# A change to a kernel

A Trainium2 kernel in Tile. Each change is traced through the code before it is run; then its result is given, and at the end why.

## The inputs

From the reference program:

~~~python
D_MODEL = 2048
BATCH = 1
SEQ = 512
DEPTH = 1
N_MIXERS = 3
GRID_W = 64
BRANCH_W = D_MODEL
NORM_EPS = 1e-6
POOL_WINDOWS = (2, 4, 8, 16)
N_POOL_GROUPS = 4
POOL_GROUP_DIM = BRANCH_W // N_POOL_GROUPS
GLA_HEADS = 4
GLA_KEY_W = D_MODEL // 2
GLA_VAL_W = BRANCH_W
GLA_DK = GLA_KEY_W // GLA_HEADS
GLA_DV = GLA_VAL_W // GLA_HEADS
GLA_LOWRANK = 16
GLA_TAU = 16.0
GLA_CHUNK = 64
ATTN_HEAD_DIM = 128
ATTN_HEADS = BRANCH_W // ATTN_HEAD_DIM
ATTN_KV_HEADS = 4
ATTN_GROUP = ATTN_HEADS // ATTN_KV_HEADS
ATTN_Q_W = ATTN_HEADS * ATTN_HEAD_DIM
ATTN_KV_W = ATTN_KV_HEADS * ATTN_HEAD_DIM
ATTN_BLOCK = 128
ROPE_AXIS_DIM = ATTN_HEAD_DIM // 2
ROPE_THETA = 10000.0
HEAD_DIM = 64
A_Q_HEADS = 12
A_KV_HEADS = 4
A_GROUP = A_Q_HEADS // A_KV_HEADS
WINDOW = 128
BLOCK = 128
B_HEADS = 12
C_HEADS = 4
C_HEAD_DIM = 128
MEM_TOKENS = 256
N_BRANCHES = 3
A_WIDTH = A_Q_HEADS * HEAD_DIM
A_KV_WIDTH = A_KV_HEADS * HEAD_DIM
B_WIDTH = B_HEADS * HEAD_DIM
C_WIDTH = C_HEADS * C_HEAD_DIM
def setup_inputs(seed=0):
    out = dict(first_inputs(seed))
    for name, value in second_inputs(seed + 1).items():
        if name != "x":
            out[name + "_2"] = value
    return out
def setup_inputs(seed=0):
    import zlib
    import numpy as np
    out = dict(_drawn_inputs(seed))
    spreads = {}
    factors = {'b_mod': 4.053,
     'pool_scale': 2.941,
     'norm_gain_2': 8.0,
     'mem_norm_gain_2': 8.0,
     'q_gain_a_2': 8.0,
     'k_gain_a_2': 8.0,
     'sinks_a_2': 200.0,
     'q_gain_b_2': 8.0,
     'k_gain_b_2': 8.0,
     'q_gain_c_2': 8.0,
     'k_gain_c_2': 8.0}
    for name, (base, spread) in spreads.items():
        noise = np.random.default_rng([zlib.crc32(name.encode()), seed]).standard_normal(out[name].shape)
        drawn = base * np.exp(spread * noise) if base else spread * noise
        out[name] = __import__('jax').numpy.asarray(drawn.astype(out[name].dtype))
    for name, factor in factors.items():
        out[name] = (out[name] * factor).astype(out[name].dtype)
    return out
~~~

## The kernel

This version passes the check below. Parts that the changes do not touch are left out, as marked.

~~~python
import numpy as np
from contextlib import ExitStack
import concourse.bass as bass
import concourse.tile as tile
from concourse import mybir
F32 = mybir.dt.float32
F32R = mybir.dt.float32r
AF = mybir.ActivationFunctionType
ALU = mybir.AluOpType
AX = mybir.AxisListType
PSUM = bass.MemoryType.PSUM
P = 128
D = 2048
T = 512
NT = T // P
NK = D // P
MEM = 256
EPS = 1e-6
NEG = -1e30
POOL_WINDOWS = (2, 4, 8, 16)
SLOPES = [float(v) for v in np.exp2(np.float32(-8.0) * np.arange(1, 13, dtype=np.float32) / np.float32(12))]
R_BMOD, R_C, R_PS, R_NG, R_MG, R_QA, R_KA, R_QB, R_KB, R_QC, R_KC = 0, 48, 64, 80, 96, 112, 113, 114, 115, 116, 117
NROWS = 118
QA, KA, VA, ZA, QB, KB, VB, ZB, FB, GL = 0, 768, 1024, 1280, 2048, 2816, 3584, 4352, 5120, 6156
class Stream:
    def __init__(self, nc, plan, raw, hl, bufs, ahead):
        self.nc, self.plan, self.hlp = nc, plan, hl
        self.raw, self.bufs, self.out = raw, bufs, 0
        self.ahead = ahead
        self.nd = self.ns = 0
        self.raws, self.ready, self.queue = {}, [], []
        self.gemv = None
    def _dma(self):
        pool, w, row0, kc, n, segs, key = self.plan[self.nd]
        raw = self.raw.tile([P, 1024], F32, tag="raw", name="raw")
        v = raw[:, : kc * n].rearrange("p (j n) -> p j n", n=n)
        for c0, m, d0 in segs:
            src = w[row0 : row0 + kc * P, c0 : c0 + m].rearrange("(j p) n -> p j n", p=P)
            self.nc.sync.dma_start(v[:, :, d0 : d0 + m], src)
        self.raws[self.nd] = v
        self.out += 1
        self.nd += 1
    def pump(self):
        while self.nd < len(self.plan) and self.out < self.bufs:
            self._dma()
    def _piece(self):
        if not self.queue:
            self.pump()
            if self.ns >= self.nd:
                return False
            pool, w, row0, kc, n, segs, key = self.plan[self.ns]
            v = self.raws.pop(self.ns)
            self.ns += 1
            if key is None:
                h = kc // 2
                self.queue = [(pool, v[:, :h, :], None, False), (pool, v[:, h:, :], None, True)]
            else:
                self.queue = [(pool, v, key, True)]
        pool, v, key, last = self.queue.pop(0)
        if key is None:
            kc, n = v.shape[1], v.shape[2]
            hi = self.hlp.tile([P, 512], F32R, tag="whi", name="whi")
            lo = self.hlp.tile([P, 512], F32R, tag="wlo", name="wlo")
            h3 = hi[:, : kc * n].rearrange("p (j n) -> p j n", n=n)
            l3 = lo[:, : kc * n].rearrange("p (j n) -> p j n", n=n)
            self.nc.scalar.copy(h3, v)
            self.nc.vector.tensor_tensor(out=l3, in0=v, in1=h3.bitcast(F32), op=ALU.subtract)
            self.ready.append((h3, l3))
        else:
            self.gemv(key, v)
        if last:
            self.out -= 1
            self.pump()
        return True
    def whole(self):
        self.pump()
        self.ns += 1
        return self.raws.pop(self.ns - 1)
    def done(self):
        self.out -= 1
        self.pump()
    def fill(self, n):
        while len(self.ready) < n and self._piece():
            pass
    def take(self, n=1):
        self.fill(n + self.ahead)
        r, self.ready = self.ready[:n], self.ready[n:]
        return r
def build(tc, nc, x, vecs, bgate, fg, sinks, bforget, w_mod, w_pin, w_grp, w_pout, mem, w_in, w_kv,
          w_ba, w_bb, w_bc, w_out, ident, tri, dmask, rel, csel, edge, out):
    es = ExitStack()
    with es:
        _build(es, tc, nc, x, vecs, bgate, fg, sinks, bforget, w_mod, w_pin, w_grp, w_pout, mem, w_in, w_kv,
               w_ba, w_bb, w_bc, w_out, ident, tri, dmask, rel, csel, edge, out)
def _build(es, tc, nc, x, vecs, bgate, fg, sinks, bforget, w_mod, w_pin, w_grp, w_pout, mem, w_in, w_kv,
           w_ba, w_bb, w_bc, w_out, ident, tri, dmask, rel, csel, edge, out):
    V, S, PE = nc.vector, nc.scalar, nc.tensor
    mult, add, sub, vmax, vmin = ALU.mult, ALU.add, ALU.subtract, ALU.max, ALU.min
    def r32(ap):
        return ap.bitcast(F32)
    plan = []
    def ent(w, kp, segs, n=512, kc=2, pool="S", key=None, row0=None):
        plan.append((pool, w, kp * kc * P if row0 is None else row0, kc, n, segs, key))
    for kp in range(8):
        for c in range(2):
            ent(w_kv, kp, [(512 * c, 512, 0)])
    for kp in range(8):
        ent(w_pin, kp, [(0, 512, 0)])
        ent(w_pin, kp, [(512, 384, 0)], n=384)
    shifts = [(k, c) for k in range(NK) for c in range(2)]
    def plan_shift(n):
        for k, c in shifts[:n]:
            ent(w_mod, 0, [(1024 * c, 1024, 0)], n=1024, kc=1, row0=k * P, key=("s", c, k))
        del shifts[:n]
    for r in range(2):
        ent(w_pin, 0, [(896, 128, 0)], n=128, kc=8, row0=1024 * r)
        plan_shift(2)
    def plan_group(w, segs, n=512, grp=None, gate=None, shift=0):
        for kp in range(8):
            if gate is not None:
                ent(w_mod, kp, [(4096 + 512 * gate, 512, 0)], key=("g", gate, kp))
            ent(w, kp, segs, n=n)
            plan_shift(shift)
            if grp is not None and kp in (3, 6):
                plan_grp(grp, kp == 6)
    def plan_grp(g, half):
        ent(w_grp, 0, [(0, 512, 0)], row0=512 * g + 256 * half)
    for g in (2, 3):
        plan_group(w_pin, [(512 * g, 512, 0)], grp=g - 2, shift=2)
    plan_grp(2, 0)
    plan_grp(2, 1)
    for g in range(4):
        plan_group(w_pin, [(2048 + 512 * g, 512, 0)], grp=3 if g == 0 else None)
    for cg in range(4):
        plan_group(w_pout, [(512 * cg, 512, 0)], gate=cg)
    CG = [(5120, 346), (5466, 346), (5812, 344)]
    for c0, n in CG:
        plan_group(w_in, [(c0, n, 0)], n=n)
    for a in range(2):
        plan_group(w_in, [(QA + 384 * a, 384, 0), (KA + 128 * a, 128, 384)])
        plan_group(w_in, [(VA + 128 * a, 128, 0), (ZA + 384 * a, 384, 128)])
    for b in range(3):
        plan_group(w_in, [(QB + 256 * b, 256, 0), (KB + 256 * b, 256, 256)])
        plan_group(w_in, [(VB + 256 * b, 256, 0), (ZB + 256 * b, 256, 256)])
    BR = [(w_ba, 0, 3), (w_bb, 6, 3), (w_bc, 12, 2)]
    def plan_branch(cg, i):
        w, _, npair = BR[i]
        for kp in range(npair):
            ent(w, kp, [(512 * cg, 512, 0)])
    for cg in range(4):
        for i in range(3):
            plan_group(w_in, [(GL + 2048 * i + 512 * cg, 512, 0)])
        for i in range(3):
            plan_branch(cg, i)
    for cg in range(4):
        plan_group(w_out, [(512 * cg, 512, 0)])
    mod_plan = [("G", w_mod, j2 * 256, 2, 512, [(2048 + 512 * q, 512, 0)], ("h", q, j2)) for q in range(4) for j2 in range(8)]
    base = es.enter_context(tc.tile_pool(name="base", bufs=1))
    rawp = es.enter_context(tc.tile_pool(name="rawp", bufs=3))
    hlp = es.enter_context(tc.tile_pool(name="hlp", bufs=4))
    psp = es.enter_context(tc.tile_pool(name="psp", bufs=1, space=PSUM))
    drp = es.enter_context(tc.tile_pool(name="drp", bufs=1, space=bass.MemoryType.DRAM))
    xg_d = drp.tile([T, D], F32, name="xg_d")
    idf = base.tile([P, P], F32, name="idf")
    cols = base.tile([P, NROWS], F32, name="cols")
    gains = base.tile([P, 4], F32, name="gains")
    ones = base.tile([P, P], F32, name="ones")
    csil = base.tile([P, NK], F32, name="csil")
    r12 = base.tile([P, NT], F32, name="r12")
    r1 = base.tile([P, NT], F32, name="r1")
    st2 = base.tile([P, 2, 4, NT], F32, name="st2")
    def bank(tag, name=None):
        return psp.tile([P, 512], F32, tag=tag, name=name or tag)
    st = Stream(nc, plan, rawp, hlp, 3, 2)
    lanes = [[], []]
    credit = [0.0, 0.0]
    def advance(lane=0):
        side = lanes[lane]
        while side:
            try:
                next(side[0][0])
                return
            except StopIteration:
                side.pop(0)
    def step():
        for lane, side in enumerate(lanes):
            if side:
                credit[lane] += side[0][1]
                while side and credit[lane] >= 1:
                    credit[lane] -= 1
                    advance(lane)
    def drain(lane=0):
        while lanes[lane]:
            advance(lane)
    def aside(gen, rate=1.0, lane=0):
        lanes[lane].append((gen, rate))
    def mm(ps, lhsT, rhs, start=False, stop=False):
        PE.matmul(ps, lhsT=lhsT, rhs=rhs, start=start, stop=stop)
    def mm3(ps, sh, sl, mh, ml, start, stop):
        mm(ps, sh, mh, start=start)
        mm(ps, sh, ml)
        mm(ps, sl, mh, stop=stop)
    def tile_steps(banks, k0, one, first, last, evac):
        if last:
            halves = st.take(2)
            hc = halves[0][0].shape[1]
            for b, ps in enumerate(banks):
                for i, (wh, wl) in enumerate(halves):
                    for j in range(hc):
                        one(ps, b, k0 + i * hc + j, wh[:, j, :], wl[:, j, :], first and i + j == 0, i == 1 and j == hc - 1)
                        if (j % 2 or j == hc - 1) and (i == 0 or j < hc - 1):
                            step()
                if evac is not None:
                    evac(b, ps)
                step()
        else:
            for i in range(2):
                ((wh, wl),) = st.take(1)
                hc = wh.shape[1]
                for b, ps in enumerate(banks):
                    for j in range(hc):
                        one(ps, b, k0 + i * hc + j, wh[:, j, :], wl[:, j, :], first and i + j == 0, False)
                    step()
    def chan_tile(banks, k0, ah, al, first, last, evac=None):
        def one(ps, b, k, wh, wl, start, stop):
            c = slice(b * P, (b + 1) * P)
            mm3(ps, wh[:, c], wl[:, c], ah[k], al[k], start, stop)
        tile_steps(banks, k0, one, first, last, evac)
    def tok_tile(banks, k0, ah, al, first, last, n=512, evac=None):
        def one(ps, b, k, wh, wl, start, stop):
            c = slice(b * P, (b + 1) * P)
            mm3(ps[:, :n], ah[k][:, c], al[k][:, c], wh[:, :n], wl[:, :n], start, stop)
        tile_steps(banks, k0, one, first, last, evac)
    def rsqrt(pool, y, ss, inv, n):
        a = pool.tile([P, n], F32, tag="rs_a", name="rs_a", bufs=2)
        t = pool.tile([P, n], F32, tag="rs_t", name="rs_t", bufs=2)
        V.tensor_scalar(out=a, in0=ss, scalar1=inv, scalar2=EPS, op0=mult, op1=add)
        S.activation(t, a, AF.Sqrt)
        V.reciprocal(y, t)
        V.tensor_tensor(out=t, in0=y, in1=y, op=mult)
        V.tensor_tensor(out=t, in0=t, in1=a, op=mult)
        V.tensor_scalar(out=t, in0=t, scalar1=-0.5, scalar2=1.5, op0=mult, op1=add)
        V.tensor_tensor(out=y, in0=y, in1=t, op=mult)
    M4 = ["m0", "m1", "m2", "m3"]
    S4 = ["s0", "s1", "s2", "s3"]
    kvp = ExitStack()
    kvpool = kvp.enter_context(tc.tile_pool(name="kvp", bufs=1))
    mkv = kvpool.tile([P, 2, 1024], F32, name="mkv")
    yhs = ExitStack()
    yhp = yhs.enter_context(tc.tile_pool(name="yhp", bufs=1))
    xq = [yhp.tile([P, 4, T], F32, tag=f"yh{q}", name=f"xq{q}") for q in range(4)]
    xnT = [xq[k // 4][:, k % 4, :] for k in range(NK)]
    p0 = ExitStack()
    a0 = p0.enter_context(tc.tile_pool(name="a0", bufs=1))
    mod = Stream(nc, mod_plan, p0.enter_context(tc.tile_pool(name="gp", bufs=9)), None, 9, 0)
    rows = a0.tile([P, P], F32, name="rows")
    def nat(w, i, q, tag):
        t = base.tile([P, T], F32, tag=tag, name="nat")
        nc.sync.dma_start(t, w[i * P : (i + 1) * P, q * T : (q + 1) * T])
        return t
    nc.sync.dma_start(idf, ident)
    mems = [[nat(mem, i, 0, f"h_h{4 * i}")] for i in range(2)]
    nc.sync.dma_start(rows[:NROWS, :], vecs)
    st.pump()
    for q in range(1, 4):
        for i in range(2):
            mems[i].append(nat(mem, i, q, f"h_h{4 * i + q}"))
    V.memset(ones, 1.0)
    b = bank("s3")
    PE.transpose(b[:, :NROWS], rows[:NROWS, :], idf[:NROWS, :NROWS])
    V.tensor_copy(cols, b[:, :NROWS])
    nb = [0]
    def next_bank():
        nb[0] += 1
        return bank(S4[nb[0] % 3])
    memt = []
    def mem_pair(cp):
        b = next_bank()
        mh = a0.tile([P, 2, MEM], F32R, tag="memh", name="memh", bufs=4)
        ml = a0.tile([P, 2, MEM], F32R, tag="meml", name="meml", bufs=4)
        for c in range(2):
            k = 2 * cp + c
            for i in range(2):
                PE.transpose(b[:, c * MEM + i * P : c * MEM + (i + 1) * P], mems[i][k // 4][:, (k % 4) * P : (k % 4 + 1) * P], idf)
        for c in range(2):
            k = 2 * cp + c
            g = cols[:, R_MG + k : R_MG + k + 1]
            S.activation(mh[:, c, :], b[:, c * MEM : (c + 1) * MEM], AF.Copy, scale=g)
            V.scalar_tensor_tensor(out=ml[:, c, :], in0=b[:, c * MEM : (c + 1) * MEM], scalar=g, in1=r32(mh[:, c, :]), op0=mult, op1=sub)
            memt.append((mh[:, c, :], ml[:, c, :]))
    mem_pair(0)
    S.activation(csil, cols[:, R_C : R_C + NK], AF.Silu)
    bsc1 = a0.tile([P, NK], F32, name="bsc1")
    V.tensor_scalar(out=bsc1, in0=cols[:, R_BMOD + 16 : R_BMOD + 32], scalar1=1.0, scalar2=None, op0=add)
    for i, (r, d) in enumerate(((R_QA, 64), (R_QB, 64), (R_QC, 128))):
        V.tensor_scalar(out=gains[:, i : i + 1], in0=cols[:, r : r + 1], scalar1=float(np.float32(d) ** np.float32(-0.5)),
                        scalar2=None, op0=mult)
    mem_pair(1)
    ssq = a0.tile([P, 6, 4], F32, name="ssq")
    ssx = a0.tile([P, 6], F32, name="ssx")
    rx = a0.tile([P, 6], F32, name="rx")
    xts = [[] for _ in range(NT)]
    def squares(ts, i):
        for q, t in enumerate(ts):
            junk = a0.tile([P, T], F32, tag="junk", name="junk")
            S.activation(junk, t, AF.Square, accum_out=ssq[:, i, q : q + 1])
            if q % 2:
                yield
    def x_prep():
        for tt in range(NT + 1):
            if tt < NT:
                yield from squares(xts[tt], tt)
                V.tensor_reduce(out=ssx[:, tt : tt + 1], in_=ssq[:, tt, :], axis=AX.X, op=add)
                rsqrt(a0, rx[:, tt : tt + 1], ssx[:, tt : tt + 1], 1.0 / D, 1)
                yield
# ... lines 316 to 318 left out
            if tt:
                for q in range(4):
                    b = next_bank()
                    for c in range(4):
                        PE.transpose(b[:, c * P : (c + 1) * P], xts[tt - 1][q][:, c * P : (c + 1) * P], idf)
                    (V.tensor_copy if q % 2 else S.copy)(xq[q][:, :, (tt - 1) * P : tt * P], b.rearrange("p (c t) -> p c t", t=P))
                    yield
    def mem_scales():
        for i in range(2):
            yield from squares(mems[i], 4 + i)
        V.tensor_reduce(out=ssx[:, 4:6], in_=ssq[:, 4:6, :], axis=AX.X, op=add)
        rsqrt(a0, rx[:, 4:6], ssx[:, 4:6], 1.0 / D, 2)
    h_h, h_l = [], []
    colb = bank("s3", "colb")
    accs = {}
    more = {}
    def gemv(key, v):
        kind, g, j2 = key
        if kind != "h":
            more[kind](g, j2, v)
            return
        if j2 == 0:
            accs[g] = [a0.tile([P, 512], F32, tag=f"acc{e}", name="acc", bufs=2) for e in range(2)]
        for e in range(2):
# ... lines 343 to 346 left out
            else:
                V.scalar_tensor_tensor(out=acc, in0=v[:, e, :], scalar=w, in1=acc, op0=mult, op1=add)
    def col_sums(g):
        for q in range(4):
            for e in range(2):
                mm(colb[:, 4 * g + q : 4 * g + q + 1], accs[g][e][:, q * P : (q + 1) * P], ones[:, 0:1], start=e == 0, stop=e == 1)
    def make_xs(k):
        scl = a0.tile([P, 1], F32, tag="scl", name="scl", bufs=4)
        V.tensor_tensor(out=scl, in0=colb[:, k : k + 1], in1=bsc1[:, k : k + 1], op=add)
        S.activation(xnT[k], xnT[k], AF.Copy, scale=scl)
        S.copy(h_h[k], xnT[k])
    made = [0]
    def modulation():
        for q in range(5):
            for j in range(8):
# ... lines 362 to 364 left out
                k = 4 * q - 4 + j
                if q and j < 4:
                    make_xs(k)
                    yield
                if q and 1 <= j < 5:
                    V.tensor_tensor(out=h_l[k - 1], in0=xnT[k - 1], in1=r32(h_h[k - 1]), op=sub)
                    made[0] += 1
                    yield
            if q < 4:
                col_sums(q)
    st.gemv = mod.gemv = gemv
    mb = [[bank(M4[2 * c]), bank(M4[2 * c + 1])] for c in range(2)]
    def ev_mem(c):
        def ev(i, ps):
            V.tensor_scalar(out=mkv[:, i, c * 512 : (c + 1) * 512], in0=ps, scalar1=rx[:, 4 + i : 5 + i], scalar2=None, op0=mult)
        return ev
    def mem_one(ps, b, k, wh, wl, start, stop):
        c = slice(b * P, (b + 1) * P)
        mm3(ps, memt[k][0][:, c], memt[k][1][:, c], wh, wl, start, stop)
    for kp in range(8):
        if kp < 6:
            mem_pair(kp + 2)
        for c in range(2):
# ... lines 388 to 393 left out
            if i == 1:
                aside(x_prep(), 0.9)
                aside(mem_scales(), 0.5)
            if i == 7:
                aside(modulation(), 0.25, 1)
            if i == 12:
                drain()
                h_h.extend(base.tile([P, T], F32R, tag=f"h_h{k}", name=f"h_h{k}") for k in range(NK))
                h_l.extend(base.tile([P, T], F32R, tag=f"h_l{k}", name=f"h_l{k}") for k in range(NK))
            tile_steps(mb[c], 2 * kp, mem_one, kp == 0, kp == 7, ev_mem(c))
    mod.bufs = 9
    def pace(rate):
        lanes[1][0] = (lanes[1][0][0], rate)
    ub = [bank(t) for t in M4]
    u1 = [bank(t) for t in S4[:3]]
    for kp in range(8):
        while made[0] <= 2 * kp + 1:
            advance(1)
        if kp == 0:
            pace(0.7)
        chan_tile(ub, 2 * kp, h_h, h_l, kp == 0, kp == 7)
        chan_tile(u1, 2 * kp, h_h, h_l, kp == 0, kp == 7)
    drain(1)
    p0.close()
    ys = ExitStack()
    yp = ys.enter_context(tc.tile_pool(name="yp", bufs=1))
    yr = [yp.tile([P, T], F32, tag=f"yl{k}", name=f"yr{k}") for k in range(NK)]
    y_h, y_l = [None] * NK, [None] * NK
    p1 = ExitStack()
    a1 = p1.enter_context(tc.tile_pool(name="a1", bufs=1))
    ups = [a1.tile([P, 4, 528], F32, name=f"up{i}") for i in range(2)]
    edg = a1.tile([P, 4, 2, 8], F32, name="edg")
    nc.sync.dma_start(edg, edge)
    for up in ups:
        V.memset(up[:, :, 0:8], 0.0)
        V.memset(up[:, :, 520:528], 0.0)
    def evac_u(g):
        def ev(b, ps):
            S.copy(ups[g % 2][:, b, 8:520], ps)
        return ev
    def pooled(i, cp, ph, pl):
        up = ups[i % 2]
        w = POOL_WINDOWS[i]
        for c in range(2):
            ct = 2 * cp + c
            o = 8 - w // 2
            src, s0, span = up[:, ct, :], o, 1
            while span < w:
                n = T + w - 2 * span
                t = a1.tile([P, 528], F32, tag=f"tr{span % 3}", name="tr", bufs=1)
                V.tensor_tensor(out=t[:, :n], in0=src[:, s0 : s0 + n], in1=src[:, s0 + span : s0 + span + n], op=add)
                src, s0 = t, 0
                span *= 2
                if span < w:
                    yield
            hw = w // 2
            V.tensor_tensor(out=src[:, :hw], in0=src[:, :hw], in1=edg[:, i, 0, :hw], op=mult)
            if hw > 1:
                V.tensor_tensor(out=src[:, T - hw + 1 : T], in0=src[:, T - hw + 1 : T], in1=edg[:, i, 1, : hw - 1], op=mult)
            praw = a1.tile([P, T], F32, tag="praw", name="praw", bufs=2)
            V.scalar_tensor_tensor(out=praw, in0=src[:, :T], scalar=1.0 / w, in1=up[:, ct, 8:520], op0=mult, op1=sub)
            S.copy(ph[c], praw)
            V.tensor_tensor(out=pl[c], in0=praw, in1=r32(ph[c]), op=sub)
            yield
    grp_banks = {}
    def new_pool(i, cp):
        ph = [a1.tile([P, T], F32R, tag=f"ph{c}", name="ph") for c in range(2)]
        pl = [a1.tile([P, T], F32R, tag=f"pl{c}", name="pl") for c in range(2)]
        aside(pooled(i, cp, ph, pl), 0.32)
        return ph, pl
    def grp_tile(i, cp, pool):
        drain()
        if cp == 0:
            grp_banks[i] = [bank(t) for t in S4]
        chan_tile(grp_banks[i], 0, pool[0], pool[1], cp == 0, cp == 1)
    def grp_out(i):
        for ct in range(4):
            k = 4 * i + ct
            S.activation(yr[k], grp_banks[i][ct], AF.Copy, scale=cols[:, R_PS + k : R_PS + k + 1])
            yield
    def evac_g(g):
        yh = yhp.tile([P, 4, T], F32R, tag=f"yh{g}", name=f"y_h{g}")
        def ev(b, ps):
            k = 4 * g + b
            y_h[k] = yh[:, b, :]
            sg = a1.tile([P, T], F32, tag="sg", name="sg", bufs=2)
            S.activation(sg, ps, AF.Silu)
            V.tensor_tensor(out=sg, in0=yr[k], in1=sg, op=mult)
            S.copy(y_h[k], sg)
            y_l[k] = yp.tile([P, T], F32R, tag=f"yl{k}", name=f"y_l{k}")
            V.tensor_tensor(out=y_l[k], in0=sg, in1=r32(y_h[k]), op=sub)
        return ev
    def pool_loop(evac, grp=None):
        banks = [bank(t) for t in M4]
        if grp is not None:
            pool = new_pool(grp, 0)
        for kp in range(8):
            chan_tile(banks, 2 * kp, h_h, h_l, kp == 0, kp == 7, evac=evac)
            if grp is not None and kp == 3:
                grp_tile(grp, 0, pool)
                pool = new_pool(grp, 1)
            if grp is not None and kp == 6:
                grp_tile(grp, 1, pool)
                aside(grp_out(grp), 0.5)
    sacc = [a1.tile([P, 1024], F32, name=f"sacc{c}") for c in range(2)]
    def shift_part(c, k, v):
        w, v = csil[:, k : k + 1], v[:, 0, :]
        if k == 0:
            V.tensor_scalar(out=sacc[c], in0=v, scalar1=w, scalar2=None, op0=mult)
        else:
            V.scalar_tensor_tensor(out=sacc[c], in0=v, scalar=w, in1=sacc[c], op0=mult, op1=add)
    more["s"] = shift_part
    shf = a1.tile([P, NK], F32, name="shf")
    def add_shift():
        for k in range(NK + 1):
            if k < NK:
                S.activation(xnT[k], xnT[k], AF.Identity, bias=shf[:, k : k + 1])
                S.copy(h_h[k], xnT[k])
            if k:
                V.tensor_tensor(out=h_l[k - 1], in0=xnT[k - 1], in1=r32(h_h[k - 1]), op=sub)
            yield
    gacc = {}
    def gate_part(cg, kp, v):
        if kp == 0:
            gacc[cg] = yp.tile([P, 512], F32, tag="gacc", name="gacc", bufs=2)
        for j in range(2):
            k = 2 * kp + j
            if k == 0:
                V.tensor_scalar(out=gacc[cg], in0=v[:, j, :], scalar1=csil[:, k : k + 1], scalar2=None, op0=mult)
            else:
                V.scalar_tensor_tensor(out=gacc[cg], in0=v[:, j, :], scalar=csil[:, k : k + 1], in1=gacc[cg], op0=mult, op1=add)
    more["g"] = gate_part
    for b in range(4):
        evac_u(0)(b, ub[b])
    for b in range(3):
        evac_u(1)(b, u1[b])
    ub = [bank("s3")]
    for r in range(2):
        chan_tile(ub, 8 * r, h_h, h_l, r == 0, r == 1, evac=lambda b, ps: evac_u(1)(3, ps))
    for g in (2, 3):
        pool_loop(evac_u(g), grp=g - 2)
    pool = new_pool(2, 0)
    sb = bank("m0", "shb")
    for k in range(NK):
        mm(sb[:, k : k + 1], sacc[k // 8][:, (k % 8) * P : (k % 8 + 1) * P], ones[:, 0:1], start=True, stop=True)
    V.tensor_tensor(out=shf, in0=sb[:, 0:NK], in1=cols[:, R_BMOD : R_BMOD + NK], op=add)
    grp_tile(2, 0, pool)
    pool = new_pool(2, 1)
    aside(add_shift(), 1.0, 1)
    grp_tile(2, 1, pool)
    aside(grp_out(2), 0.5)
    while lanes[1]:
        advance(1)
    for g in range(4):
        pool_loop(evac_g(g), grp=3 if g == 0 else None)
    pob = [bank(t) for t in M4]
    for kp in range(6):
        tok_tile(pob, 2 * kp, y_h, y_l, kp == 0, False)
    drain()
    p1.close()
    p2 = ExitStack()
    a2 = p2.enter_context(tc.tile_pool(name="a2", bufs=1))
    fgr = a2.tile([P, D], F32, name="fgr")
    nc.sync.dma_start(fgr, fg.partition_broadcast(P))
    bgr = a2.tile([P, D], F32, name="bgr")
    nc.sync.dma_start(bgr, bgate.partition_broadcast(P))
    def new_x(cg, ts, xrs, xgs):
        for tt in range(NT + 1):
            if tt < NT:
                V.tensor_tensor(out=xrs[tt], in0=ts[tt], in1=xrs[tt], op=add)
                xgs.append(a2.tile([P, 512], F32, tag=f"xg{tt}", name="xg"))
                V.tensor_tensor(out=xgs[tt], in0=xrs[tt], in1=fgr[:, cg * 512 : (cg + 1) * 512], op=mult)
            if tt:
                S.activation(ts[tt - 1], xrs[tt - 1], AF.Square, accum_out=st2[:, 0, cg, tt - 1 : tt])
                S.activation(ts[tt - 1], xgs[tt - 1], AF.Square, accum_out=st2[:, 1, cg, tt - 1 : tt])
            yield
    def transp_hn(cg, xgs):
        yield
        yield
        for ct in range(4):
            k = 4 * cg + ct
            b = bank(S4[ct])
            for tt in range(NT):
                PE.transpose(b[:, tt * P : (tt + 1) * P], xgs[tt][:, ct * P : (ct + 1) * P], idf)
            g = cols[:, R_NG + k : R_NG + k + 1]
            S.activation(h_h[k], b, AF.Copy, scale=g)
            V.scalar_tensor_tensor(out=h_l[k], in0=b, scalar=g, in1=r32(h_h[k]), op0=mult, op1=sub)
            yield
        for tt in range(NT):
            nc.sync.dma_start(xg_d[tt * P : (tt + 1) * P, cg * 512 : (cg + 1) * 512], xgs[tt])
    def row_scales():
        ssum = a2.tile([P, 2, NT], F32, name="ssum")
        for q in range(2):
            V.tensor_tensor(out=ssum[:, q, :], in0=st2[:, q, 0, :], in1=st2[:, q, 1, :], op=add)
            for cg in (2, 3):
                V.tensor_tensor(out=ssum[:, q, :], in0=ssum[:, q, :], in1=st2[:, q, cg, :], op=add)
        rsqrt(a2, r1, ssum[:, 0, :], 1.0 / D, NT)
        V.tensor_tensor(out=ssum[:, 1, :], in0=ssum[:, 1, :], in1=r1, op=mult)
        V.tensor_tensor(out=ssum[:, 1, :], in0=ssum[:, 1, :], in1=r1, op=mult)
        rsqrt(a2, r12, ssum[:, 1, :], 1.0 / D, NT)
        V.tensor_tensor(out=r12, in0=r12, in1=r1, op=mult)
        yield
    for cg in range(4):
        banks = [bank(t) for t in M4] if cg else pob
        xrs = []
        xgs = []
        grow = a2.tile([P, 512], F32, tag="grow", name="grow", bufs=2)
        ts = []
        def ev(tt, ps, cg=cg, grow=grow, ts=ts, xrs=xrs, xgs=xgs):
            t = a2.tile([P, 512], F32, tag=f"t{tt}", name="t")
            V.tensor_tensor(out=t, in0=ps, in1=grow, op=mult)
            ts.append(t)
            if tt == NT - 1:
                aside(new_x(cg, ts, xrs, xgs), 0.3)
        for kp in range(0 if cg else 6, 8):
            if kp == 6:
                drain()
                for tt in range(NT):
                    xr = a2.tile([P, 512], F32, tag=f"xr{tt}", name="xr")
                    nc.sync.dma_start(xr, x[tt * P : (tt + 1) * P, cg * 512 : (cg + 1) * 512])
                    xrs.append(xr)
            if kp == 7:
                gp = bank("s3", "gps")
                mm(gp, ones, gacc[cg], start=True, stop=True)
                V.tensor_tensor(out=grow, in0=gp, in1=bgr[:, cg * 512 : (cg + 1) * 512], op=add)
            tok_tile(banks, 2 * kp, y_h, y_l, kp == 0, kp == 7, evac=ev)
        aside(transp_hn(cg, xgs), 0.3)
    aside(row_scales(), 0.25)
    c0, n0 = CG[0]
    cb = [bank(t) for t in M4]
    for kp in range(6):
        tok_tile(cb, 2 * kp, h_h, h_l, kp == 0, False, n=n0)
    drain()
    p2.close()
    ys.close()
    yhs.close()
    us = ExitStack()
    uraw_p = us.enter_context(tc.tile_pool(name="uraw", bufs=1))
    ur = [uraw_p.tile([P, T], F32, tag=f"ur{k}", name=f"ur{k}") for k in range(NK)]
    p3 = ExitStack()
    a3 = p3.enter_context(tc.tile_pool(name="a3", bufs=1))
    idr = a3.tile([P, P], F32R, name="idr")
    S.copy(idr, idf)
    dmf = a3.tile([P, P], F32, name="dmf")
    nc.sync.dma_start(dmf, dmask)
    dmr = a3.tile([P, P], F32R, name="dmr")
    S.copy(dmr, dmf)
    rels = a3.tile([P, 256], F32, name="rels")
    nc.sync.dma_start(rels, rel)
    csl = a3.tile([P, 12], F32, name="csl")
    nc.sync.dma_start(csl, csel)
    snk = a3.tile([P, 12], F32, name="snk")
    nc.sync.dma_start(snk, sinks.partition_broadcast(P))
    bfg = a3.tile([P, 12], F32, name="bfg")
    nc.sync.dma_start(bfg, bforget.partition_broadcast(P))
    def new_qk():
        return a3.tile([P, NT, 524], F32, tag="qk", name="qk")
    def new_vz():
        return a3.tile([P, NT, 512], F32, tag="vz", name="vz")
    def scaled(i, dst, src, tt):
        if i % 2:
            S.activation(dst, src, AF.Copy, scale=r12[:, tt : tt + 1])
        else:
            V.tensor_scalar(out=dst, in0=src, scalar1=r12[:, tt : tt + 1], scalar2=None, op0=mult)
    def head_norm(t, c0, nh, d, k0=None, kdup=None):
        w = nh * d
        nt = t.shape[1]
        ss = a3.tile([P, nt, nh], F32, tag="hss", name="hss", bufs=2)
        rr = a3.tile([P, nt, nh], F32, tag="hrr", name="hrr", bufs=2)
        for tt in range(nt):
            sq = a3.tile([P, 512], F32, tag="sq", name="sq", bufs=2)
            S.activation(sq[:, :w], t[:, tt, c0 : c0 + w], AF.Square)
            V.tensor_reduce(out=ss[:, tt, :], in_=sq[:, :w].rearrange("p (h d) -> p h d", d=d), axis=AX.X, op=add)
            yield
        fl = lambda q: q.rearrange("p a b -> p (a b)")
        rsqrt(a3, fl(rr), fl(ss), 1.0 / d, nt * nh)
        yield
        for tt in range(nt):
            nq = nh if kdup is None else k0
            v = t[:, tt, c0 : c0 + nq * d].rearrange("p (h d) -> p h d", d=d)
            V.tensor_tensor(out=v, in0=v, in1=rr[:, tt, :nq].unsqueeze(2).to_broadcast([P, nq, d]), op=mult)
            if kdup is not None:
                nk = nh - k0
                kv = t[:, tt, c0 + nq * d : c0 + w].rearrange("p (h d) -> p h d", d=d)
                for e in range(2):
                    V.tensor_tensor(out=kdup[tt][:, :, e, :], in0=kv, in1=rr[:, tt, k0:].unsqueeze(2).to_broadcast([P, nk, d]), op=mult)
            yield
    nside = [0]
    def transp_split(srcs, hi, lo, gain):
        b = bank(S4[2 + nside[0] % 2])
        nside[0] += 1
        for i, s in enumerate(srcs):
            PE.transpose(b[:, i * P : (i + 1) * P], s, idf)
        n = len(srcs) * P
        S.activation(hi, b[:, :n], AF.Copy, scale=gain)
        V.scalar_tensor_tensor(out=lo, in0=b[:, :n], scalar=gain, in1=r32(hi), op0=mult, op1=sub)
    qkh = a3.tile([P, 6, T], F32R, name="qkh")
    qkl = a3.tile([P, 6, T], F32R, name="qkl")
    vhl = a3.tile([P, 2048], F32R, name="vhl")
    mov = a3.tile([P, T], F32R, name="mov")
    ct2 = a3.tile([P, T], F32R, name="ct2")
    def forget(qk):
        lf = a3.tile([P, 512], F32, tag="pt", name="lf", bufs=2).rearrange("p (t h) -> p t h", t=NT)
        trs = a3.tile([P, T], F32, tag="sq", name="trs", bufs=2)
        nc.sync.dma_start(trs, tri)
        V.memset(lf, 0.0)
        xl = a3.tile([P, NT, 12], F32, name="xl")
        el = a3.tile([P, NT, 12], F32, name="el")
        V.tensor_tensor(out=xl, in0=qk[:, :, 0:12], in1=bfg.unsqueeze(1).to_broadcast([P, NT, 12]), op=add)
        S.activation(el, xl, AF.Abs)
        S.activation(el, el, AF.Exp, scale=-1.0)
        wl = a3.tile([P, NT, 12], F32, name="wl")
        fl = a3.tile([P, NT, 12], F32, name="fl")
        V.tensor_scalar(out=wl, in0=el, scalar1=1.0, scalar2=None, op0=add)
        V.scalar_tensor_tensor(out=fl, in0=wl, scalar=-1.0, in1=el, op0=add, op1=sub)
# ... lines 709 to 712 left out
        V.tensor_tensor(out=fl, in0=fl, in1=wl, op=mult)
        V.tensor_tensor(out=el, in0=el, in1=fl, op=sub)
        V.scalar_tensor_tensor(out=lf[:, :, 0:12], in0=xl, scalar=0.0, in1=el, op0=vmin, op1=sub)
# ... lines 716 to 727 left out
        V.tensor_tensor(out=mov[32:64, :], in0=b[32:64, :], in1=r32(mov[32:64, :]), op=sub)
        S.copy(ct2[64:128, :], b[64:128, :])
        V.tensor_tensor(out=ct2[96:128, :], in0=b[96:128, :], in1=r32(ct2[96:128, :]), op=sub)
        yield
    def split_v(srcs, dst, d):
        for i, s in enumerate(srcs):
            dv = dst[i]
            S.copy(dv[:, :, :d], s)
            V.tensor_tensor(out=dv[:, :, d:], in0=s, in1=r32(dv[:, :, :d]), op=sub)
    def attend(kind, unit, qk, vz):
# ... lines 738 to 779 left out
        hs, its = {}, {}
        def head_state(h):
            if h not in hs:
                s = {}
                s["nm"] = a3.tile([P, NT], F32, tag="nm", name="nm", bufs=3)
                s["den"] = a3.tile([P, NT], F32, tag="den", name="den", bufs=3)
                if kind == "B":
                    s["cs"] = a3.tile([P, T], F32R, tag="cst", name="cst", bufs=2)
                    S.activation(s["cs"], r32(ct2), AF.Copy, scale=csl[:, h0 + h : h0 + h + 1])
                hs[h] = s
            return hs[h]
        def release(h):
            s = hs[h]
            if kind == "C":
                V.reciprocal(s["den"], s["den"])
                un_[0] = a3.tile([P, NT, P], F32, tag="un", name="un", bufs=2)
                V.tensor_tensor(out=un_[0], in0=s["o"].rearrange("p (q e) -> p q e", q=NT),
                                in1=s["den"].unsqueeze(2).to_broadcast([P, NT, d]), op=mult)
            else:
                s["src"] = mkv[:, 1, 256 * (h % 2) : 256 * (h % 2) + 256].rearrange("p (q e) -> p q e", q=NT)
                V.tensor_reduce(out=s["src"], in_=s["o"].rearrange("p (q two e) -> p q e two", q=NT, two=2), axis=AX.X, op=add)
        def finish(h):
# ... lines 802 to 807 left out
            if kind == "A":
                se = a3.tile([P, NT], F32, tag="se", name="se", bufs=2)
# ... lines 810 to 812 left out
            if h % 2 == 0:
                un_[0] = a3.tile([P, NT, P], F32, tag="un", name="un", bufs=2)
            u = un_[0][:, :, 64 * (h % 2) : 64 * (h % 2) + 64]
            V.tensor_tensor(out=u, in0=s["src"], in1=s["den"].unsqueeze(2).to_broadcast([P, NT, d]), op=mult)
# ... lines 817 to 819 left out
        def s0(e):
# ... lines 821 to 838 left out
            pt = a3.tile([P, 512], F32, tag="pt", name="pt", bufs=2)
# ... lines 840 to 858 left out
        def s2(e):
            h, segs = items[e]
            n = segs[-1][1] + segs[-1][2]
            pt = its[e]
            b = bank("s2")
            for i in range(n // P):
                PE.transpose(b[:, i * P : (i + 1) * P], pt[:, i * P : (i + 1) * P], idf)
            ph = a3.tile([P, 512], F32R, tag="pth", name="pth", bufs=2)
            pl = a3.tile([P, 512], F32R, tag="ptl", name="ptl", bufs=2)
            S.copy(ph[:, :n], b[:, :n])
            V.tensor_tensor(out=pl[:, :n], in0=b[:, :n], in1=r32(ph[:, :n]), op=sub)
            its[e] = (ph, pl)
# ... lines 871 to 892 left out
        def flush(e, force=False):
            for q in pend:
                q[2] += 1
            if pend and (force or pend[0][2] > 1):
                un, chunk, _ = pend.pop(0)
                b = bank(S4[(e + 1) % 2])
                for tt in range(NT):
                    PE.transpose(b[:, tt * P : (tt + 1) * P], un[:, tt, :], idf)
                V.tensor_copy(ur[chunk], b)
# ... lines 902 to 928 left out
    def mem_keys():
        yield from head_norm(mkv, 0, 4, 128)
        for h in range(4):
            transp_split([mkv[:, m, h * P : (h + 1) * P] for m in range(2)], kch[:, h, :], kcl[:, h, :], cols[:, R_KC : R_KC + 1])
            yield
    qk, vz = new_qk(), new_vz()
    def ev0(tt, ps):
        scaled(tt, qk[:, tt, 0:346], ps[:, :346], tt)
    def ev1(tt, ps):
        scaled(tt, qk[:, tt, 346:524], ps[:, :178], tt)
        scaled(tt + 1, vz[:, tt, 0:168], ps[:, 178:346], tt)
    def ev2(tt, ps):
        scaled(tt, vz[:, tt, 168:512], ps[:, :344], tt)
    rrow = mkv[:, 0, :T]
    def r_row():
        dg = a3.tile([P, 512], F32, tag="pt", name="dg", bufs=2)
        for tt in range(NT):
            V.tensor_scalar(out=dg[:, tt * P : (tt + 1) * P], in0=idf, scalar1=r12[:, tt : tt + 1], scalar2=None, op0=mult)
        yield
        yield
        b = bank("s1")
        mm(b, ones, dg, start=True, stop=True)
        S.copy(rrow, b)
        yield
    def proj(dst, last):
        banks = [bank(t) for t in M4]
        def ev(tt, ps):
            scaled(tt, dst[:, tt, 0:512], ps, tt)
        for kp in range(8):
            if last and kp == 7:
                drain()
            tok_tile(banks, 2 * kp, h_h, h_l, kp == 0, kp == 7, evac=ev)
    aside(mem_keys(), 0.2)
    for kp in (6, 7):
# ... lines 963 to 967 left out
        for kp in range(8):
# ... lines 969 to 979 left out
    def split_u():
        for k in list(range(12, 16)) + list(range(12)):
            S.copy(u_h[k], ur[k])
            V.tensor_tensor(out=u_l[k], in0=ur[k], in1=r32(u_h[k]), op=sub)
            yield
# ... lines 985 to 987 left out
    def set_banks():
        nbk[0] += 1
        return [bank(t) for t in (S4 if nbk[0] > 2 and nbk[0] % 2 else M4)]
    def new_g(i, ct):
        if i == 1:
            return a4.tile([P, T], F32, tag=f"g{ct}", name="g")
        return uraw_p.tile([P, T], F32, tag=f"gx{ct}" if i == 0 else f"ur{12 + ct}", name="g")
    def logits(cg, i):
        nonlocal a4
        banks = set_banks()
        def ev(ct, ps):
            g = new_g(i, ct)
            gt[i, ct] = g
            V.tensor_tensor(out=g, in0=ps, in1=rrow, op=mult)
            S.activation(g, g, AF.Sigmoid)
        for kp in range(8):
            if cg == 0 and i == 1 and kp == 7:
                drain()
                p3.close()
                a4 = p4.enter_context(tc.tile_pool(name="a4", bufs=1))
                u_h.extend(a4.tile([P, T], F32R, name=f"u_h{k}") for k in range(NK))
                u_l.extend(a4.tile([P, T], F32R, name=f"u_l{k}") for k in range(NK))
                aside(split_u(), 0.4)
            chan_tile(banks, 2 * kp, h_h, h_l, kp == 0, kp == 7, evac=ev)
    def branch(cg, i):
        banks = set_banks()
        _, k0, npair = BR[i]
        def ev(ct, ps):
            g = gt[i, ct]
            if i == 0:
                y = g if cg == 3 else uraw_p.tile([P, T], F32, tag=f"ur{4 * cg + ct}", name="yraw")
                V.tensor_tensor(out=y, in0=ps, in1=g, op=mult)
                yt[4 * cg + ct] = y
            else:
                y = yt[4 * cg + ct]
                V.tensor_tensor(out=g, in0=ps, in1=g, op=mult)
                V.tensor_tensor(out=y, in0=y, in1=g, op=add)
        for kp in range(npair):
            chan_tile(banks, k0 + 2 * kp, u_h, u_l, kp == 0, kp == npair - 1, evac=ev)
    def split_ys(ks):
        for k in ks:
            S.copy(h_h[k], yt[k])
            V.tensor_tensor(out=h_l[k], in0=yt[k], in1=r32(h_h[k]), op=sub)
            yield
# ... lines 1032 to 1050 left out
        def ev(tt, ps, cg=cg, xs=xs):
            V.scalar_tensor_tensor(out=xs[tt], in0=xs[tt], scalar=r1[:, tt : tt + 1], in1=ps, op0=mult, op1=add)
            nc.sync.dma_start(out[tt * P : (tt + 1) * P, cg * 512 : (cg + 1) * 512], xs[tt])
        for kp in range(8):
# ... lines 1055 to 1092 left out
def kernel(**inputs):
    import concourse.bacc as bacc
    from concourse.bass_utils import run_bass_kernel_spmd
    nc = bacc.Bacc("TRN2", target_bir_lowering=False, num_devices=1, dynamic_dma_scratch_size=1024)
    arrays = {k: np.ascontiguousarray(a) for k, a in host_arrays(inputs).items()}
    aps = {k: nc.dram_tensor(k, a.shape, mybir.dt.from_np(a.dtype), kind="ExternalInput").ap() for k, a in arrays.items()}
    o = nc.dram_tensor("out_0_dram", (T, D), F32, kind="ExternalOutput").ap()
    with tile.TileContext(nc) as tc:
        with tc.manual_schedule():
            build(tc, nc, out=o, **aps)
    r = run_bass_kernel_spmd(nc, [arrays], core_ids=[0])
    return r.results[0]["out_0_dram"].reshape(1, T, D)
~~~

## The check

Each version is built for the chip and then run in the instruction-level simulator with its race detector on. The run must end, and the outputs must be finite and agree with the reference within bounds. A version can fail by a data race, a semaphore race, a deadlock, NaN or inf, wrong values, a read of memory that it has not written, or a refusal by the build. The simulator fills memory that was never written with NaN and refuses most reads of bytes that still belong to an earlier tile. Tile gives a tile its slot at its first write; tiles of one tag take their slots in the order in which the code first writes them, while other ready work may be reordered; a deadlock over slots is found when the kernel is built.

## Change 1, to the kernel above

~~~diff
--- before.py
+++ after.py
@@ -115,22 +115,17 @@
     for r in range(2):
         ent(w_pin, 0, [(896, 128, 0)], n=128, kc=8, row0=1024 * r)
         plan_shift(2)
-    def plan_group(w, segs, n=512, grp=None, gate=None, shift=0):
+    GRP = {2: {2: (0, 0), 4: (0, 1), 7: (1, 0)}, 3: {2: (1, 1), 4: (2, 0), 6: (2, 1)}, 4: {3: (3, 0), 6: (3, 1)}}
+    def plan_group(w, segs, n=512, grp={}, gate=None, shift=0):
         for kp in range(8):
             if gate is not None:
                 ent(w_mod, kp, [(4096 + 512 * gate, 512, 0)], key=("g", gate, kp))
             ent(w, kp, segs, n=n)
             plan_shift(shift)
-            if grp is not None and kp in (3, 6):
-                plan_grp(grp, kp == 6)
-    def plan_grp(g, half):
-        ent(w_grp, 0, [(0, 512, 0)], row0=512 * g + 256 * half)
-    for g in (2, 3):
-        plan_group(w_pin, [(512 * g, 512, 0)], grp=g - 2, shift=2)
-    plan_grp(2, 0)
-    plan_grp(2, 1)
-    for g in range(4):
-        plan_group(w_pin, [(2048 + 512 * g, 512, 0)], grp=3 if g == 0 else None)
+            if kp in grp:
+                ent(w_grp, 0, [(0, 512, 0)], row0=512 * grp[kp][0] + 256 * grp[kp][1])
+    for g in range(2, 8):
+        plan_group(w_pin, [(512 * g, 512, 0)], grp=GRP.get(g, {}), shift=2)
     for cg in range(4):
         plan_group(w_pout, [(512 * cg, 512, 0)], gate=cg)
     CG = [(5120, 346), (5466, 346), (5812, 344)]
@@ -432,35 +427,35 @@
             S.copy(ups[g % 2][:, b, 8:520], ps)
         return ev
     def pooled(i, cp, ph, pl):
-        up = ups[i % 2]
+        up = ups[i % 2][:, 2 * cp : 2 * cp + 2, :]
         w = POOL_WINDOWS[i]
-        for c in range(2):
-            ct = 2 * cp + c
-            o = 8 - w // 2
-            src, s0, span = up[:, ct, :], o, 1
-            while span < w:
-                n = T + w - 2 * span
-                t = a1.tile([P, 528], F32, tag=f"tr{span % 3}", name="tr", bufs=1)
-                V.tensor_tensor(out=t[:, :n], in0=src[:, s0 : s0 + n], in1=src[:, s0 + span : s0 + span + n], op=add)
-                src, s0 = t, 0
-                span *= 2
-                if span < w:
-                    yield
-            hw = w // 2
-            V.tensor_tensor(out=src[:, :hw], in0=src[:, :hw], in1=edg[:, i, 0, :hw], op=mult)
-            if hw > 1:
-                V.tensor_tensor(out=src[:, T - hw + 1 : T], in0=src[:, T - hw + 1 : T], in1=edg[:, i, 1, : hw - 1], op=mult)
-            praw = a1.tile([P, T], F32, tag="praw", name="praw", bufs=2)
-            V.scalar_tensor_tensor(out=praw, in0=src[:, :T], scalar=1.0 / w, in1=up[:, ct, 8:520], op0=mult, op1=sub)
-            S.copy(ph[c], praw)
-            V.tensor_tensor(out=pl[c], in0=praw, in1=r32(ph[c]), op=sub)
-            yield
+        src, s0, span = up, 8 - w // 2, 1
+        while span < w:
+            n = T + w - 2 * span
+            t = a1.tile([P, 2, 528], F32, tag=f"tr{span % 3}", name="tr", bufs=1)
+            V.tensor_tensor(out=t[:, :, :n], in0=src[:, :, s0 : s0 + n], in1=src[:, :, s0 + span : s0 + span + n], op=add)
+            src, s0 = t, 0
+            span *= 2
+            yield
+        hw = w // 2
+        e0 = edg[:, i, 0, :hw].unsqueeze(1).to_broadcast([P, 2, hw])
+        V.tensor_tensor(out=src[:, :, :hw], in0=src[:, :, :hw], in1=e0, op=mult)
+        if hw > 1:
+            e1 = edg[:, i, 1, : hw - 1].unsqueeze(1).to_broadcast([P, 2, hw - 1])
+            V.tensor_tensor(out=src[:, :, T - hw + 1 : T], in0=src[:, :, T - hw + 1 : T], in1=e1, op=mult)
+        praw = a1.tile([P, 2, T], F32, tag="praw", name="praw")
+        V.scalar_tensor_tensor(out=praw, in0=src[:, :, :T], scalar=1.0 / w, in1=up[:, :, 8:520], op0=mult, op1=sub)
+        yield
+        S.copy(ph, praw)
+        yield
+        V.tensor_tensor(out=pl, in0=praw, in1=r32(ph), op=sub)
+        yield
     grp_banks = {}
     def new_pool(i, cp):
-        ph = [a1.tile([P, T], F32R, tag=f"ph{c}", name="ph") for c in range(2)]
-        pl = [a1.tile([P, T], F32R, tag=f"pl{c}", name="pl") for c in range(2)]
-        aside(pooled(i, cp, ph, pl), 0.32)
-        return ph, pl
+        ph = a1.tile([P, 2, T], F32R, tag="ph", name="ph")
+        pl = a1.tile([P, 2, T], F32R, tag="pl", name="pl")
+        aside(pooled(i, cp, ph, pl), 0.3)
+        return [ph[:, c, :] for c in range(2)], [pl[:, c, :] for c in range(2)]
     def grp_tile(i, cp, pool):
         drain()
         if cp == 0:
@@ -483,18 +478,20 @@
             y_l[k] = yp.tile([P, T], F32R, tag=f"yl{k}", name=f"y_l{k}")
             V.tensor_tensor(out=y_l[k], in0=sg, in1=r32(y_h[k]), op=sub)
         return ev
-    def pool_loop(evac, grp=None):
+    pool = [None]
+    def pool_loop(evac, grp={}, before=None):
         banks = [bank(t) for t in M4]
-        if grp is not None:
-            pool = new_pool(grp, 0)
         for kp in range(8):
+            if before is not None:
+                before(kp)
             chan_tile(banks, 2 * kp, h_h, h_l, kp == 0, kp == 7, evac=evac)
-            if grp is not None and kp == 3:
-                grp_tile(grp, 0, pool)
-                pool = new_pool(grp, 1)
-            if grp is not None and kp == 6:
-                grp_tile(grp, 1, pool)
-                aside(grp_out(grp), 0.5)
+            if kp in grp:
+                i, cp = grp[kp]
+                grp_tile(i, cp, pool[0])
+                if cp:
+                    aside(grp_out(i), 0.5)
+                if (i, cp) not in ((2, 1), (3, 1)):
+                    pool[0] = new_pool(i + cp, 1 - cp)
     sacc = [a1.tile([P, 1024], F32, name=f"sacc{c}") for c in range(2)]
     def shift_part(c, k, v):
         w, v = csil[:, k : k + 1], v[:, 0, :]
@@ -504,6 +501,7 @@
             V.scalar_tensor_tensor(out=sacc[c], in0=v, scalar=w, in1=sacc[c], op0=mult, op1=add)
     more["s"] = shift_part
     shf = a1.tile([P, NK], F32, name="shf")
+    shifted = [0]
     def add_shift():
         for k in range(NK + 1):
             if k < NK:
@@ -511,6 +509,7 @@
                 S.copy(h_h[k], xnT[k])
             if k:
                 V.tensor_tensor(out=h_l[k - 1], in0=xnT[k - 1], in1=r32(h_h[k - 1]), op=sub)
+                shifted[0] += 1
             yield
     gacc = {}
     def gate_part(cg, kp, v):
@@ -527,25 +526,28 @@
         evac_u(0)(b, ub[b])
     for b in range(3):
         evac_u(1)(b, u1[b])
+    pool[0] = new_pool(0, 0)
     ub = [bank("s3")]
     for r in range(2):
         chan_tile(ub, 8 * r, h_h, h_l, r == 0, r == 1, evac=lambda b, ps: evac_u(1)(3, ps))
-    for g in (2, 3):
-        pool_loop(evac_u(g), grp=g - 2)
-    pool = new_pool(2, 0)
-    sb = bank("m0", "shb")
-    for k in range(NK):
-        mm(sb[:, k : k + 1], sacc[k // 8][:, (k % 8) * P : (k % 8 + 1) * P], ones[:, 0:1], start=True, stop=True)
-    V.tensor_tensor(out=shf, in0=sb[:, 0:NK], in1=cols[:, R_BMOD : R_BMOD + NK], op=add)
-    grp_tile(2, 0, pool)
-    pool = new_pool(2, 1)
-    aside(add_shift(), 1.0, 1)
-    grp_tile(2, 1, pool)
-    aside(grp_out(2), 0.5)
-    while lanes[1]:
-        advance(1)
-    for g in range(4):
-        pool_loop(evac_g(g), grp=3 if g == 0 else None)
+    def begin_shift(kp):
+        if kp < 7:
+            return
+        drain()
+        sb = bank("s3", "shb")
+        for k in range(NK):
+            mm(sb[:, k : k + 1], sacc[k // 8][:, (k % 8) * P : (k % 8 + 1) * P], ones[:, 0:1], start=True, stop=True)
+        V.tensor_tensor(out=shf, in0=sb[:, 0:NK], in1=cols[:, R_BMOD : R_BMOD + NK], op=add)
+        aside(add_shift(), 0.5, 1)
+    pool_loop(evac_u(2), grp=GRP[2])
+    def after_shift(kp):
+        while shifted[0] <= 2 * kp + 1:
+            advance(1)
+    pool_loop(evac_u(3), grp=GRP[3], before=begin_shift)
+    pool[0] = new_pool(3, 0)
+    pool_loop(evac_g(0), grp=GRP[4], before=after_shift)
+    for g in range(1, 4):
+        pool_loop(evac_g(g))
     pob = [bank(t) for t in M4]
     for kp in range(6):
         tok_tile(pob, 2 * kp, y_h, y_l, kp == 0, False)
~~~

### Trace

1. Hunks in the diff's order.
 - Plan: `GRP` names which `w_grp` half follows which `kp`; w_pin groups 2..7 go through one loop with `shift=2`.
 - `pooled`: handles both channel tiles at once; `tr` tiles become [P,2,528], `praw` [P,2,T] with one buffer.
 - `new_pool`: tags `ph`, `pl`, each [P,2,T]; returns lists of slices.
 - `pool_loop`: takes a dict and a `before` hook, with `pool[0]` as state.
 - `shifted`: counter raised in `add_shift`.
 - Driver: `new_pool(0, 0)` moves before the "s3" tile; `begin_shift` (bank "s3") runs inside group 3 and `after_shift` gates group 4.

2. Stream order. The plan per `kp` is w_pin, two shift entries, then a `w_grp` half if `kp in grp`. The consumer runs `chan_tile(banks, 2 * kp, ...)` and then `grp_tile` when `kp in grp`. Group 2: kp 2, 4, 7 give (0,0), (0,1), (1,0) on both sides. Group 3: 2, 4, 6 give (1,1), (2,0), (2,1). Group 4: 3, 6 give (3,0), (3,1). Row offset 512*i+256*cp equals the old one, and columns 512*g for g=4..7 are the old 2048+512*(g-4). The orders match entry for entry.

3. Shift entries. There are 32. Two per r give 4, group 2 takes 16, and group 3 takes the last 12 by kp=5; later slices are empty. Does `begin_shift` at kp=7 read `sacc` complete? The kp=6 w_pin entry lies after kp=5's shift entries, and the stream is served in order, so all 32 `gemv` calls come before kp=7. The body of `gemv` is partly left out, but it is unchanged and dispatches "s" to `shift_part`. Complete.

4. Pool chain. `pool[0] = new_pool(i + cp, 1 - cp)` yields (0,1), (1,0), (1,1), (2,0), (2,1), (3,1); it is skipped after (2,1) and (3,1), and (3,0) is made explicitly. Each `grp_tile(i, cp, pool[0])` meets its own pair, and `drain()` finishes `pooled` first. `ph` and `pl` have one buffer; the next `new_pool` comes after the matmuls that read the old tile, so the next write waits for them.

5. Does `ups` get overwritten early? `evac_u(2)` writes ups[0] at group 2, kp=7; pooled(0,1) was drained at kp=4. `evac_u(3)` writes ups[1] at group 3, kp=7; pooled(1,1) was drained at kp=2. pooled(1,0) begins after group 2's kp=4, when ups[1] tile 3 has long been written by the "s3" evacuation. pooled(2,0) begins after group 3's kp=2, after ups[0] was refilled. pooled(3,0) begins after group 3 returns. No conflict.

6. Arithmetic of `pooled`, w=16: s0=0, n=526, reading up to column 527 of 528; then n=524, 520, 512, the last reading [8:520] of tr1. Tags alternate tr1, tr2, tr1, tr2, and each old tile's last read is emitted before its tag is written again. For w=2: s0=7, n=512, one add. The edge factors depend on `i` only, so broadcasting over two tiles is the same product. Operands are SBUF on VectorE with at most two free dimensions, which the `lf` and `bfg` instructions elsewhere already have; all start at partition 0. `S.copy(ph, praw)` and the subtraction write F32R, which the matmul reads as `ph[:, c, :]`.

7. Space, in bytes per partition while a1 is open. base: 65536 for h_h and h_l plus about 1792; rawp 12288; hlp 16384; mkv 8192; yhp 32768; yp 32768+4096. a1: ups 16896, edg 256, tr 8448, praw 4096, ph and pl 8192, sg 4096, sacc 8192, shf 64, in all 50240. Total 224064; the growth is 4224, from `tr` alone. The Trainium skill gives 224 KiB active (229376), and its 208 KiB figure subtracts a 16 KiB scratch. The old total, 219840, is already above 208 KiB and builds, which fits `dynamic_dma_scratch_size=1024`; if that is 1 KiB per partition the room is about 223 KiB. About 4 KiB would remain; the carveout's exact form is not printed.

8. Bank "s3" for `shb`. grp_banks[2] holds s0..s3 from group 3's kp=4; (2,1) ends at kp=6 and `grp_out(2)` is queued. `begin_shift` drains first, so the read of grp_banks[2][3] is emitted before the first matmul into `sb`. grp_banks[3] takes s3 only at group 4's kp=3, after the `shf` add read `sb`. Likewise grp_banks[1] comes after a drain that includes `grp_out(0)`, and grp_banks[2] after `grp_out(1)`.

9. Can `add_shift` alter `h_h` under group 3? At kp=7 group 3 reads h_h[14], h_h[15]. The last tile has hc=1, so each bank makes 2 steps, 8 in all; at rate 0.5 that is 4 advances, k=0..3. Those rows were read at kp=0 and 1, and Tile orders the rewrite after those matmuls. Group 3 therefore uses unshifted values throughout, as before.

10. Can group 4 read unshifted rows? Before kp, `while shifted[0] <= 2 * kp + 1: advance(1)`: kp=0 needs 2 counts, kp=3 needs 8, kp=7 needs 16. The count rises after h_l[k-1] is emitted, so both rows are ready. k=16 brings the count to 16, so the loop ends. The leftover generator is popped by a later step.

11. `evac_g(0)` calls `yhp.tile` with tag "yh0" before the loop, while xnT[3] still has its h_l read pending at k=4. Does that take xq[0]'s slot early? The slot is given at first write, `S.copy(y_h[k], sg)` at kp=7; by then `after_shift(7)` has emitted all uses of xq. evac_g(1) to evac_g(3) are made after the loop. The late write keeps the order free of a cycle.

12. Does `yr` arrive in time? `grp_out(3)` is queued at group 4's kp=6 at rate 0.5 and ends within the next tile or two; `evac_g(3)` runs at group 7's kp=7. yr[0..11] were drained earlier. Good.

13. Weighing. The riskiest access is the shifting of h_h in the midst of two projections; `while shifted[0] <= 2 * kp + 1` and the start at kp=7 bound it from both sides. The next risk is the "yh0" tile requested early, covered by slots being given at first write, and then the space, some 4 KiB below the estimated limit. No step reached a fault, so the forecast is a pass.

Verdict before the run: it passes the check (chance of passing: 87 in 100).

### Result

The version passed the check. It also gave the right result on a Trainium2 chip.

## Why change 1 passed

A near version deadlocked:

~~~text
DeadlockException: Deadlock detected!
Tile raw_2669 (needed by I-2670, InstDMACopy from kernel.py::39) is waiting for a slot of tag 'raw' (without tag= or offset=, a tile's tag is its name) of pool 'rawp' (bufs=3); all of that tag's slots are held by raw_2551, raw_2589, raw_2617.
Tile shb_2643 (needed by I-2644, InstMatmult from kernel.py::193) is waiting for a slot of tag 's3' of pool 'psp' (bufs=1); all of that tag's slots are held by s3_2486.
If the tiles on a line above must be live at the same time, raise bufs= for their tag or give some of them another tag.
  line 1096, in kernel: with tile.TileContext(nc) as tc:
~~~

From that version to this one:

~~~diff
--- before.py
+++ after.py
@@ -480,9 +480,9 @@
         return ev
     pool = [None]
-    def pool_loop(evac, grp={}, at=None):
+    def pool_loop(evac, grp={}, before=None):
         banks = [bank(t) for t in M4]
         for kp in range(8):
-            if at is not None and kp == at[0]:
-                at[1]()
+            if before is not None:
+                before(kp)
             chan_tile(banks, 2 * kp, h_h, h_l, kp == 0, kp == 7, evac=evac)
             if kp in grp:
@@ -502,4 +502,5 @@
     more["s"] = shift_part
     shf = a1.tile([P, NK], F32, name="shf")
+    shifted = [0]
     def add_shift():
         for k in range(NK + 1):
@@ -509,4 +510,5 @@
             if k:
                 V.tensor_tensor(out=h_l[k - 1], in0=xnT[k - 1], in1=r32(h_h[k - 1]), op=sub)
+                shifted[0] += 1
             yield
     gacc = {}
@@ -529,5 +531,8 @@
     for r in range(2):
         chan_tile(ub, 8 * r, h_h, h_l, r == 0, r == 1, evac=lambda b, ps: evac_u(1)(3, ps))
-    def begin_shift():
+    def begin_shift(kp):
+        if kp < 7:
+            return
+        drain()
         sb = bank("s3", "shb")
         for k in range(NK):
@@ -536,9 +541,10 @@
         aside(add_shift(), 0.5, 1)
     pool_loop(evac_u(2), grp=GRP[2])
-    pool_loop(evac_u(3), grp=GRP[3], at=(7, begin_shift))
+    def after_shift(kp):
+        while shifted[0] <= 2 * kp + 1:
+            advance(1)
+    pool_loop(evac_u(3), grp=GRP[3], before=begin_shift)
     pool[0] = new_pool(3, 0)
-    pool_loop(evac_g(0), grp=GRP[4])
-    while lanes[1]:
-        advance(1)
+    pool_loop(evac_g(0), grp=GRP[4], before=after_shift)
     for g in range(1, 4):
         pool_loop(evac_g(g))
~~~

Here `bank("s3", "shb")` shares its single buffer with grp_banks[2][3]. `grp_tile(2, 1)` runs at group 3's kp=6, and `aside(grp_out(2), 0.5)` only queues the reads of those four banks. The hook for kp=7 comes next, with no `step()` between.

The near version's `begin_shift()` took s3 at that point. The matmuls into shb then precede, in emission order, the `S.activation(yr[k], grp_banks[i][ct], ...)` that would free the bank. Its message agrees: shb_2643 waits for 's3', held by s3_2486. The message gives only the tag, but grp_banks[2][3] is the last s3 tile that the code first writes before shb, and tiles of one tag take their slots in the order in which the code first writes them, so it is the holder. The 'raw' line is likely the same jam reaching the weight stream.

The new `drain()` ahead of `sb = bank("s3", "shb")` emits all of `grp_out(2)` first, so the holder's last read precedes the new tile's first write. The rule comes from the message and the stated slot rule: with bufs=1, a tile waits until its predecessor is released.

The other risk is group 4 reading rows half shifted. `while shifted[0] <= 2 * kp + 1` closes it; the near version lacked this gate during group 4, and what values it would have given is not run.

The trace in hindsight. Step 8 decided it: it saw that `grp_out(2)` is still queued at kp=7 and that "begin_shift drains first", which is exactly what the near version lacked. Recounted: 32 shift entries as 4 + 16 + 12; 8 steps at 0.5 giving k=0..3; counts 2, 8 and 16 for kp 0, 3 and 7; a1 at 50240 and the total at 224064 bytes, up 4224. Step 7 rested on a guess about the scratch carveout; the build settles that the kernel fits, though not the exact limit. Step 3 leaned on the partly unseen body of `gemv`. The result also settles step 11's doubt: asking early for "yh0" made no cycle.

To carry over. When a change takes a one-buffer PSUM tag in the midst of a loop, check that the previous holder's last read has already been emitted, not merely queued in a generator, before the new tile's first write.
